# Expert MLP kernel: regrouped x loads, row-ordered xT columns, output eviction moved wholly to ScalarE, and trimmed semaphores in the hand-written section

A Trainium2 kernel in Tile, reviewed for correctness before it was run.

## The reference

~~~python
import numpy as np
def setup_inputs():
    n_experts, capacity, hidden, expert_hidden = 8, 256, 512, 2048
    return {
        "x": np.random.randn(n_experts, capacity, hidden).astype(np.float32),
        "w1": np.random.randn(n_experts, hidden, expert_hidden).astype(np.float32),
        "w2": np.random.randn(n_experts, expert_hidden, hidden).astype(np.float32),
        "b1": np.random.randn(n_experts, expert_hidden).astype(np.float32),
        "b2": np.random.randn(n_experts, hidden).astype(np.float32),
    }
def reference(x: np.ndarray, w1: np.ndarray, w2: np.ndarray,
              b1: np.ndarray, b2: np.ndarray) -> np.ndarray:
    h = np.matmul(x, w1) + b1[:, np.newaxis, :]
    h = np.maximum(h, 0)
    return (np.matmul(h, w2) + b2[:, np.newaxis, :]).astype(np.float32)
import numpy as _np_drawn
_drawn = setup_inputs
def setup_inputs():
    _np_drawn.random.seed(5911908)
    return _drawn()
~~~

## The kernel before

This version passed the check below.

~~~python
from contextlib import ExitStack
import concourse.bass as bass
import concourse.tile as tile
from concourse import bass_utils, mybir
from concourse._compat import with_exitstack
@with_exitstack
def kernel_body(
    ctx: ExitStack,
    tc: tile.TileContext,
    x: bass.AP,
    w1: bass.AP,
    w2: bass.AP,
    b1: bass.AP,
    b2: bass.AP,
    out: bass.AP,
):
    nc = tc.nc
    fp32 = mybir.dt.float32
    fp16 = mybir.dt.float16
    relu = mybir.ActivationFunctionType.Relu
    PE = mybir.EngineType.PE
    E, T, H = x.shape
    M = w1.shape[2]
    P = 128
    nTB = T // P
    nKC = H // P
    nJ = M // P
    half = nJ // 2
    TURN = half - 1
    B = 32
    nB = P // B
    LAG = 3
    NW = 3
    NPH = 4
    GROUPS = {0: 4, 4: 2}
    HALVED = (E - 2, E - 1)
    X_LOADS = {2: 2, 4: 4}
    group_of = {first + i: (first, n) for first, n in GROUPS.items() for i in range(n)}
    def sbuf(name, shape, dtype):
        return ctx.enter_context(nc.sbuf_tensor(name, shape, dtype))
    def sem(name):
        return ctx.enter_context(nc.semaphore(name=name))
    ones1 = sbuf("ones1", [1, P], fp16)
    warm = sbuf("warm", [1, P], fp16)
    b2_sb = sbuf("b2_sb", [1, (LAG + E) * H], fp16)
    b1_rows = sbuf("b1_rows", [E * nB, M // nB], fp32)
    b1T = sbuf("b1T", [P, nJ * B + nB - 1], fp32)
    w1_sb = sbuf("w1_sb", [P, NW * nKC * M], fp16)
    w2_sb = sbuf("w2_sb", [P, NW * nJ * H], fp16)
    xT = sbuf("xT", [P, 2 * nKC * T], fp16)
    hT = sbuf("hT", [P, (LAG + 1) * nJ * T], fp16)
    x32 = [sbuf(f"x32_{e}", [P, nTB, H], fp32) for e in range(2)]
    x16 = {}
    for e in range(2):
        x16[e] = (sbuf(f"x_{e}", [P, nTB, H], fp16), 0, nTB)
    x_group = {}
    for first, n in X_LOADS.items():
        R = n * T // P
        x_group[first] = sbuf(f"x_{first}", [P, R, H], fp16)
        for i in range(n):
            x16[first + i] = (x_group[first], i * (P // n), R)
    results = {}
    for first, n in GROUPS.items():
        t = sbuf(f"out_{first}", [P, n * nTB, H], fp32)
        for i in range(n):
            results[first + i] = t
    results[E - 2], results[E - 1] = x32
    ph = ctx.enter_context(nc.psum_tensor("ph", [P, NPH, H], fp32))
    po = ctx.enter_context(nc.psum_tensor("po", [P, 2 * nTB * H], fp32))
    landed = {}
    def load(engine, key, **kw):
        landed[key] = sem(f"d_{key}")
        engine.dma_start(**kw).then_inc(landed[key], 16)
    s_b1 = sem("b1T")
    s_xT = sem("xT")
    s_ph = sem("ph")
    s_credit = sem("ph_free")
    s_po = sem("po")
    s_out = [sem(f"out{tb}") for tb in range(nTB)]
    s_go = sem("weights")
    s_last = sem("last_stores")
    nc.vector.sem_inc(s_last, 16 * len(HALVED))
    s_first = sem("first_loads")
    def transposes(e):
        t, p0, R = x16[e]
        n = R // nTB
        if e >= 2:
            first = max(f for f in X_LOADS if f <= e)
            nc.vector.wait_ge(landed[f"x{first}"], 16)
            nc.vector.wait_ge(s_ph, nJ * (e - 1))
        mine = xT[:, e % 2 * nKC * T : (e % 2 + 1) * nKC * T].rearrange("p (kc t) -> p kc t", kc=nKC)
        last = None
        for g in range(T // R // B):
            src = t[p0 + B * g : p0 + B * (g + 1)]
            for b in range(nB):
                block = src[:, :, b * (H // nB) : (b + 1) * (H // nB)].rearrange(
                    "p (n tb) (i kc) -> p tb kc n i", tb=nTB, kc=nKC)
                dst = mine[b * B : (b + 1) * B].rearrange(
                    "p kc (tb g i n) -> p tb g kc n i", tb=nTB, i=B, n=n)
                if n == 1:
                    last = nc.vector.transpose(out=dst[:, :, g, :, 0, :], in_=block[:, :, :, 0, :])
                    continue
                for tb in range(nTB):
                    last = nc.vector.transpose(out=dst[:, tb, g], in_=block[:, tb])
        return last
    nc.vector.memset(ones1[:], 1.0)
    tc.keep_in_program_order(nc.scalar.activation(out=warm[:], in_=ones1[:], func=relu).then_inc(s_first, 1))
    tc.keep_in_program_order(nc.scalar.dma_start(
        out=b1_rows[:], in_=b1.rearrange("e (b i) -> (e b) i", b=nB)))
    for e in range(2):
        tc.keep_in_program_order(nc.sync.dma_start(
            out=x32[e][:], in_=x[e].rearrange("(p tb) h -> p tb h", tb=nTB)))
    nc.vector.tensor_copy(out=x16[0][0][:], in_=x32[0][:])
    transposes(0)
    tc.keep_in_program_order(nc.scalar.copy(out=x16[1][0][:], in_=x32[1][:]))
    section = ctx.enter_context(ExitStack())
    by_hand = section.enter_context(tc.tile_critical(
        sync_engine=mybir.EngineType.SP, no_gpsimd_drain=True))
    def load_x(first):
        n = X_LOADS[first]
        R = n * T // P
        load(nc.gpsimd, f"x{first}", out=x_group[first][:],
             in_=x[first : first + n].rearrange("e (p r) h -> (e p) r h", r=R))
    def load_w1(e):
        if e >= NW:
            nc.gpsimd.wait_ge(s_ph, nJ * (e - NW + 1))
        at = e % NW * nKC * M
        load(nc.gpsimd, f"w1_{e}",
             out=w1_sb[:, at : at + nKC * M].rearrange("p (kc m) -> p kc m", kc=nKC),
             in_=w1[e].rearrange("(p kc) m -> p kc m", kc=nKC))
    def load_w2(e):
        if e >= NW:
            nc.gpsimd.wait_ge(s_po, nTB * (e - NW + 1))
        dst = w2_sb[:, e % NW * nJ * H : (e % NW + 1) * nJ * H].rearrange("p (j h) -> p j h", j=nJ)
        src = w2[e].rearrange("(p j) h -> p j h", j=nJ)
        cuts = (0, half, nJ) if e in HALVED else (0, nJ)
        for lo, hi in zip(cuts, cuts[1:]):
            load(nc.gpsimd, f"w2_{e}_{lo}", out=dst[:, lo:hi], in_=src[:, lo:hi])
    def flush(first):
        n = GROUPS[first]
        for tb in range(nTB):
            nc.gpsimd.wait_ge(s_out[tb], first + n)
        load(nc.gpsimd, f"out{first}", in_=results[first][:],
             out=out[first : first + n].rearrange("e (p r) h -> (e p) r h", r=n * nTB))
    nc.gpsimd.wait_ge(s_first, 1)
    load_w1(0)
    load(nc.gpsimd, "b2", out=b2_sb[:, LAG * H :],
         in_=b2.rearrange("e h -> (e h)").rearrange("(o f) -> o f", o=1))
    for s in range(1, E + LAG - 1):
        if s < E:
            if s in X_LOADS:
                load_x(s)
            load_w1(s)
        if s >= LAG:
            load_w2(s - LAG)
    load_w2(E - 1)
    tc.wait_critical_data_deps()
    for first in GROUPS:
        flush(first)
    nc.vector.sem_inc(s_last, -16 * len(HALVED))
    nc.vector.sem_inc(s_xT, 1)
    for b in range(nB):
        turned = nc.vector.transpose(
            out=b1T[b * B : (b + 1) * B, nB - 1 - b : nB - 1 - b + nJ * B],
            in_=b1_rows[:].rearrange("r (i j) -> r j i", j=nJ),
        )
    turned.then_inc(s_b1, 1)
    def evict(e, tb):
        engine = nc.vector if tb else nc.scalar
        copy = nc.vector.tensor_copy if tb else nc.scalar.copy
        first, n = group_of.get(e, (e, 1))
        rows = P // n
        at = (e - first) * rows
        engine.wait_ge(s_po, nTB * e + tb + 1)
        for k in range(n):
            bank = (e % 2 * nTB + tb) * H
            last = copy(out=results[e][at : at + rows, k * nTB + tb, :],
                        in_=po[k * rows : (k + 1) * rows, bank : bank + H])
        last.then_inc(s_out[tb], 1)
    for s in range(E + LAG):
        if s + 1 < E:
            transposes(s + 1).then_inc(s_xT, 1)
        if s >= LAG:
            evict(s - LAG, 1)
    nc.scalar.wait_ge(s_b1, 1)
    for s in range(E + LAG):
        if s < E:
            split = group_of.get(s, (s, 1))[1]
            if s > LAG:
                nc.scalar.wait_ge(s_po, nTB * (s - LAG))
            for j in range(nJ):
                mine = hT[:, s % (LAG + 1) * nJ * T : (s % (LAG + 1) + 1) * nJ * T]
                bias_at = j * B + s * nB + nB - 1
                nc.scalar.wait_ge(s_ph, nJ * s + j + 1)
                nc.scalar.activation(
                    out=mine.rearrange("p (tb j k i) -> p j tb k i", tb=nTB, j=nJ, k=split)[:, j],
                    in_=ph[:, j % NPH, 0:T].rearrange("p (tb i k) -> p tb k i", tb=nTB, k=split),
                    func=relu,
                    bias=b1T[:, bias_at : bias_at + 1],
                    scale=1.0,
                ).then_inc(s_credit, 1)
        if s >= LAG:
            evict(s - LAG, 0)
    for first in GROUPS:
        nc.scalar.wait_ge(landed[f"out{first}"], 16)
    def go(key, n=1):
        nc.sync.wait_ge(landed[key], 16)
        nc.sync.sem_inc(s_go, n)
    def store(e, p0, p1, engine):
        dst = out[e].rearrange("(p r) h -> p r h", r=nTB)
        engine.dma_start(out=dst[p0:p1], in_=results[e][p0:p1]).then_inc(s_last, 16)
    for s in range(E + LAG):
        if s == 0:
            nc.sync.wait_ge(landed["b2"], 16)
        if s < E:
            nc.sync.wait_ge(s_xT, s + 1)
            go(f"w1_{s}")
        e = s - LAG
        if e >= 2:
            for tb in range(nTB):
                nc.sync.wait_ge(s_out[tb], e - 1)
        if e >= 0 and e not in HALVED:
            go(f"w2_{e}_0", 2)
        elif e == E - 2:
            go(f"w2_{e}_0")
            go(f"w2_{e}_{half}")
        elif e == E - 1:
            go(f"w2_{e}_0")
            for tb in range(nTB):
                nc.sync.wait_ge(s_out[tb], e)
            store(E - 2, 0, P, nc.sync)
            go(f"w2_{e}_{half}")
    for tb in range(nTB):
        nc.sync.wait_ge(s_out[tb], E)
    store(E - 1, 0, P, nc.sync)
    nc.tensor.sem_inc(s_credit, NPH)
    def take(s, n=1):
        nc.tensor.wait_ge(s, n).then_inc(s, -n)
    def at(value, most):
        return nc.tensor.snap(value.with_bounds(min_val=0, max_val=most))
    with nc.Fori(0, E + LAG, 1, engines=[PE]) as s:
        nc.tensor.wait_ge(s_credit, NPH)
        w_at = at(s % NW * (nKC * M), (NW - 1) * nKC * M)
        with nc.tensor.If(s < E):
            x_at = at(s % 2 * (nKC * T), nKC * T)
            take(s_go)
            with nc.Fori(w_at, w_at + nJ, half, engines=[PE]) as w_from:
                w_from = w_from.with_bounds(min_val=0, max_val=(NW - 1) * nKC * M + half)
                for j in range(half):
                    for kc in range(nKC):
                        last = nc.tensor.matmul(
                            ph[:, j % NPH, 0:T],
                            w1_sb[:, bass.ds(w_from + (kc * M + j), P, nJ)],
                            xT[:, bass.ds(x_at + kc * T, T)],
                            start=(kc == 0),
                            stop=(kc == nKC - 1),
                        )
                        if kc == 0:
                            last.wait_op(s_credit, j + 1, "sem-ge")
                    last.then_inc(s_ph, 1)
                nc.tensor.sem_inc(s_credit, -half)
        with nc.tensor.If(s >= LAG):
            h_at = at((s + 1) % (LAG + 1) * (nJ * T), LAG * nJ * T)
            bank_at = at((s + 1) % 2 * (nTB * H), nTB * H)
            banks = [po[:, bass.ds(bank_at + tb * H, H)] for tb in range(nTB)]
            def second(tb, h_from, w2_from, j, stop=False):
                return nc.tensor.matmul(
                    banks[tb],
                    hT[:, bass.ds(h_from + (tb * nJ + j) * P, P)],
                    w2_sb[:, bass.ds(w2_from + j * H, H)],
                    start=False,
                    stop=stop,
                )
            nc.tensor.wait_ge(s_go, 1)
            for tb in range(nTB):
                nc.tensor.matmul(banks[tb], ones1[:], b2_sb[:, bass.ds(s * H, H)], start=True, stop=False)
            with nc.Fori(h_at, h_at + 2 * TURN * P, TURN * P, engines=[PE]) as h_from:
                h_from = h_from.with_bounds(min_val=0, max_val=LAG * nJ * T + TURN * P)
                w2_from = at((h_from - h_at) * (H // P) + w_at, ((NW - 1) * nJ + TURN) * H)
                nc.tensor.wait_ge(s_go, 1)
                for tb in range(nTB):
                    for j in range(TURN):
                        second(tb, h_from, w2_from, j)
                nc.tensor.sem_inc(s_go, -1)
            for tb in range(nTB):
                for j in range(2 * TURN, nJ):
                    last = second(tb, h_at, w_at, j, stop=(j == nJ - 1))
                last.then_inc(s_po, 1)
    section.close()
    landing = nc.scalar.sem_inc(s_first, 1).wait_op(s_last, 16 * len(HALVED), "sem-ge")
    tc.add_manual_dep(landing.ins, by_hand.name, mybir.DependencyInfo(
        mybir.DependencyClass.NoSync, mybir.DependencyReason.DATA), reason="behind the section")
_INS = ['x', 'w1', 'w2', 'b1', 'b2']
_OUTS = [((8, 256, 512), 'float32')]
def kernel(**inputs):
    import numpy as _np
    import concourse.bacc as _bacc
    import concourse.tile as _tile
    from concourse import mybir as _mybir
    from concourse.bass_utils import run_bass_kernel_spmd as _run
    nc = _bacc.Bacc("TRN2", target_bir_lowering=False, num_devices=1)
    arrays, args = {}, []
    for name in _INS:
        a = _np.ascontiguousarray(inputs[name])
        if a.dtype.kind in "iu":
            a = a.astype(_np.int64)
        arrays[f"in_{name}_dram"] = a
        args.append(nc.dram_tensor(f"in_{name}_dram", a.shape, _mybir.dt.from_np(a.dtype), kind="ExternalInput").ap())
    for i, (shape, dtype) in enumerate(_OUTS):
        dt = _mybir.dt.from_np(_np.dtype(dtype))
        args.append(nc.dram_tensor(f"out_{i}_dram", shape, dt, kind="ExternalOutput").ap())
    with _tile.TileContext(nc) as tc:
        kernel_body(tc, *args)
    r = _run(nc, [arrays], core_ids=[0])
    got = tuple(r.results[0][f"out_{i}_dram"] for i in range(len(_OUTS)))
    return got[0]
~~~

## The change

The change loads x for experts 2 to 5 in one DMA and for experts 6 and 7 in another. Where possible it transposes x with one VectorE instruction per block and row group, leaving xT columns in row order, and lets the ReLU activation's PSUM view put tokens back in the order the result tiles need. ScalarE now evicts both output banks of an expert with one copy per row group, so VectorE only transposes and a single `s_out` counts finished experts. Waits that other waits already imply are dropped, and the `b2` wait moves to the step that first uses it.

~~~diff
--- before.py
+++ after.py
@@ -33,9 +33,9 @@
     NW = 3
     NPH = 4
     GROUPS = {0: 4, 4: 2}
     HALVED = (E - 2, E - 1)
-    X_LOADS = {2: 2, 4: 4}
+    X_LOADS = {2: 4, 6: 2}
     group_of = {first + i: (first, n) for first, n in GROUPS.items() for i in range(n)}
     def sbuf(name, shape, dtype):
         return ctx.enter_context(nc.sbuf_tensor(name, shape, dtype))
     def sem(name):
@@ -75,34 +75,49 @@
     s_xT = sem("xT")
     s_ph = sem("ph")
     s_credit = sem("ph_free")
     s_po = sem("po")
-    s_out = [sem(f"out{tb}") for tb in range(nTB)]
+    s_out = sem("out")
     s_go = sem("weights")
     s_last = sem("last_stores")
-    nc.vector.sem_inc(s_last, 16 * len(HALVED))
+    nc.scalar.sem_inc(s_last, 16 * len(HALVED))
     s_first = sem("first_loads")
+    def rows_of(e):
+        return x16[e][2] // nTB, group_of.get(e, (e, 1))[1]
+    def by_row(e):
+        n, m = rows_of(e)
+        return n == 1 or m == 1 or n == m
+    def columns(e, ap):
+        n, m = rows_of(e)
+        if by_row(e) and n == m:
+            return ap.rearrange("p (k tb i) -> p tb k i", tb=nTB, k=m)
+        if by_row(e) and n > 1:
+            return ap.rearrange("p (n tb i) -> p tb i n", tb=nTB, n=n)
+        return ap.rearrange("p (tb i k) -> p tb k i", tb=nTB, k=m)
     def transposes(e):
         t, p0, R = x16[e]
         n = R // nTB
         if e >= 2:
             first = max(f for f in X_LOADS if f <= e)
-            nc.vector.wait_ge(landed[f"x{first}"], 16)
+            if e == first:
+                nc.vector.wait_ge(landed[f"x{first}"], 16)
             nc.vector.wait_ge(s_ph, nJ * (e - 1))
         mine = xT[:, e % 2 * nKC * T : (e % 2 + 1) * nKC * T].rearrange("p (kc t) -> p kc t", kc=nKC)
         last = None
         for g in range(T // R // B):
             src = t[p0 + B * g : p0 + B * (g + 1)]
             for b in range(nB):
-                block = src[:, :, b * (H // nB) : (b + 1) * (H // nB)].rearrange(
-                    "p (n tb) (i kc) -> p tb kc n i", tb=nTB, kc=nKC)
-                dst = mine[b * B : (b + 1) * B].rearrange(
-                    "p kc (tb g i n) -> p tb g kc n i", tb=nTB, i=B, n=n)
-                if n == 1:
-                    last = nc.vector.transpose(out=dst[:, :, g, :, 0, :], in_=block[:, :, :, 0, :])
+                block = src[:, :, b * (H // nB) : (b + 1) * (H // nB)]
+                dst = mine[b * B : (b + 1) * B]
+                if by_row(e):
+                    last = nc.vector.transpose(
+                        out=dst.rearrange("p kc (r g i) -> p g kc r i", r=R, i=B)[:, g],
+                        in_=block.rearrange("p r (i kc) -> p kc r i", kc=nKC))
                     continue
                 for tb in range(nTB):
-                    last = nc.vector.transpose(out=dst[:, tb, g], in_=block[:, tb])
+                    last = nc.vector.transpose(
+                        out=dst.rearrange("p kc (tb g i n) -> p tb g kc n i", tb=nTB, i=B, n=n)[:, tb, g],
+                        in_=block.rearrange("p (n tb) (i kc) -> p tb kc n i", tb=nTB, kc=nKC)[:, tb])
         return last
     nc.vector.memset(ones1[:], 1.0)
     tc.keep_in_program_order(nc.scalar.activation(out=warm[:], in_=ones1[:], func=relu).then_inc(s_first, 1))
     tc.keep_in_program_order(nc.scalar.dma_start(
@@ -137,10 +152,9 @@
         for lo, hi in zip(cuts, cuts[1:]):
             load(nc.gpsimd, f"w2_{e}_{lo}", out=dst[:, lo:hi], in_=src[:, lo:hi])
     def flush(first):
         n = GROUPS[first]
-        for tb in range(nTB):
-            nc.gpsimd.wait_ge(s_out[tb], first + n)
+        nc.gpsimd.wait_ge(s_out, first + n)
         load(nc.gpsimd, f"out{first}", in_=results[first][:],
              out=out[first : first + n].rearrange("e (p r) h -> (e p) r h", r=n * nTB))
     nc.gpsimd.wait_ge(s_first, 1)
     load_w1(0)
@@ -156,52 +170,46 @@
     load_w2(E - 1)
     tc.wait_critical_data_deps()
     for first in GROUPS:
         flush(first)
-    nc.vector.sem_inc(s_last, -16 * len(HALVED))
-    nc.vector.sem_inc(s_xT, 1)
+    nc.scalar.sem_inc(s_last, -16 * len(HALVED))
     for b in range(nB):
         turned = nc.vector.transpose(
             out=b1T[b * B : (b + 1) * B, nB - 1 - b : nB - 1 - b + nJ * B],
             in_=b1_rows[:].rearrange("r (i j) -> r j i", j=nJ),
         )
     turned.then_inc(s_b1, 1)
-    def evict(e, tb):
-        engine = nc.vector if tb else nc.scalar
-        copy = nc.vector.tensor_copy if tb else nc.scalar.copy
+    def evict(e):
         first, n = group_of.get(e, (e, 1))
         rows = P // n
         at = (e - first) * rows
-        engine.wait_ge(s_po, nTB * e + tb + 1)
+        banks = po[:, e % 2 * nTB * H : (e % 2 + 1) * nTB * H].rearrange("p (tb h) -> p tb h", tb=nTB)
+        nc.scalar.wait_ge(s_po, nTB * (e + 1))
         for k in range(n):
-            bank = (e % 2 * nTB + tb) * H
-            last = copy(out=results[e][at : at + rows, k * nTB + tb, :],
-                        in_=po[k * rows : (k + 1) * rows, bank : bank + H])
-        last.then_inc(s_out[tb], 1)
-    for s in range(E + LAG):
-        if s + 1 < E:
-            transposes(s + 1).then_inc(s_xT, 1)
-        if s >= LAG:
-            evict(s - LAG, 1)
+            last = nc.scalar.copy(out=results[e][at : at + rows, k * nTB : (k + 1) * nTB, :],
+                                  in_=banks[k * rows : (k + 1) * rows])
+        last.then_inc(s_out, 1)
+    for e in range(1, E):
+        transposes(e).then_inc(s_xT, 1)
     nc.scalar.wait_ge(s_b1, 1)
     for s in range(E + LAG):
         if s < E:
-            split = group_of.get(s, (s, 1))[1]
             if s > LAG:
                 nc.scalar.wait_ge(s_po, nTB * (s - LAG))
             for j in range(nJ):
                 mine = hT[:, s % (LAG + 1) * nJ * T : (s % (LAG + 1) + 1) * nJ * T]
                 bias_at = j * B + s * nB + nB - 1
                 nc.scalar.wait_ge(s_ph, nJ * s + j + 1)
+                view = columns(s, ph[:, j % NPH, 0:T])
                 nc.scalar.activation(
-                    out=mine.rearrange("p (tb j k i) -> p j tb k i", tb=nTB, j=nJ, k=split)[:, j],
-                    in_=ph[:, j % NPH, 0:T].rearrange("p (tb i k) -> p tb k i", tb=nTB, k=split),
+                    out=mine.rearrange("p (tb j k i) -> p j tb k i", tb=nTB, j=nJ, k=view.shape[2])[:, j],
+                    in_=view,
                     func=relu,
                     bias=b1T[:, bias_at : bias_at + 1],
                     scale=1.0,
                 ).then_inc(s_credit, 1)
         if s >= LAG:
-            evict(s - LAG, 0)
+            evict(s - LAG)
     for first in GROUPS:
         nc.scalar.wait_ge(landed[f"out{first}"], 16)
     def go(key, n=1):
         nc.sync.wait_ge(landed[key], 16)
@@ -209,30 +217,28 @@
     def store(e, p0, p1, engine):
         dst = out[e].rearrange("(p r) h -> p r h", r=nTB)
         engine.dma_start(out=dst[p0:p1], in_=results[e][p0:p1]).then_inc(s_last, 16)
     for s in range(E + LAG):
-        if s == 0:
+        if s == LAG:
             nc.sync.wait_ge(landed["b2"], 16)
         if s < E:
-            nc.sync.wait_ge(s_xT, s + 1)
+            if s:
+                nc.sync.wait_ge(s_xT, s)
             go(f"w1_{s}")
         e = s - LAG
         if e >= 2:
-            for tb in range(nTB):
-                nc.sync.wait_ge(s_out[tb], e - 1)
+            nc.sync.wait_ge(s_out, e - 1)
         if e >= 0 and e not in HALVED:
             go(f"w2_{e}_0", 2)
         elif e == E - 2:
             go(f"w2_{e}_0")
             go(f"w2_{e}_{half}")
         elif e == E - 1:
             go(f"w2_{e}_0")
-            for tb in range(nTB):
-                nc.sync.wait_ge(s_out[tb], e)
+            nc.sync.wait_ge(s_out, e)
             store(E - 2, 0, P, nc.sync)
             go(f"w2_{e}_{half}")
-    for tb in range(nTB):
-        nc.sync.wait_ge(s_out[tb], E)
+    nc.sync.wait_ge(s_out, E)
     store(E - 1, 0, P, nc.sync)
     nc.tensor.sem_inc(s_credit, NPH)
     def take(s, n=1):
         nc.tensor.wait_ge(s, n).then_inc(s, -n)
~~~

## The check

The check is the build for the chip, then a run in the instruction-level simulator with its race detector on. The run must end, and the outputs must be finite and agree with the reference within bounds. The ways it can end:

A. it passes
B. a data race: two accesses to the same memory (SBUF, PSUM or DRAM) that nothing orders, a PSUM bank conflict among them
C. a semaphore race: a wait that different increments can meet, or an increment or clear that is not ordered with a wait and can change what the wait sees
D. deadlock or hang: instructions wait on each other for ever, whether the build finds the cycle, the simulator stops, or the run times out
E. NaN or inf turns up in an output or on the way
F. wrong values: finite, but they differ from the reference by more than the check allows
G. a read of memory that was never written or still holds another tile's data, or an access out of bounds
H. the build refuses the kernel: no space, an operand or instruction that the hardware rules do not allow, or a check of the builder such as low-precision accumulation
I. the chip stops the program with an error

## The review, before the run

Sizes: E=8, T=256, nTB=2, nKC=4, nJ=16, LAG=3. `rows_of` gives (n,m) = (1,4) for experts 0–1, (4,4) for 2–3, (4,2) for 4–5 and (2,1) for 6–7. Only experts 4–5 fail `by_row`.

**Token layout (riskiest for values).** `evict` and the stores need position (tb,k,i) of hT to hold token t = i·2m + 2k + tb.
- Experts 0–1: xT column c = tb·128 + pp with t = 2pp + tb. The view `(tb i k)`, k=4, gives pp = 4i + k, so t = 8i + 2k + tb. Correct.
- Experts 2–3: R=8, g=1, c = 32r + pp, t = 8pp + r. The view `(k tb i)` gives r = 2k + tb, pp = i. Correct.
- Experts 4–5: the old path, c = tb·128 + 4pp + nn, t = 8pp + 2nn + tb. View k=2 gives t = 4i + 2k + tb. Correct.
- Experts 6–7: R=4, g=2, c = 64r + pp, t = 4pp + r. The view `(n tb i) -> tb i n` has shape [P,2,64,2]. `k=view.shape[2]` is 64 with inner 2, so position 2i + n holds t = 4i + 2n + tb, which is twice the position plus tb. Correct.

Hidden order is unchanged: partition 32b+i, chunk kc holds h = 4(32b+i)+kc, matching the w1 load. On the `by_row` path the transpose operands are [32,4,R,32] on both sides, with three free dimensions as before. Every xT and hT column is written.

**x loads.** `x_2` is [128,8,512] and `x_6` is [128,4,512], so total SBUF is unchanged. p0 is a multiple of 32. Waiting on `landed` only at `e == first` suffices because VectorE is in order.

**xT.** Reuse is guarded by `wait_ge(s_ph, nJ * (e - 1))`. Handoff for s≥1 goes through `s_xT >= s`, SP, then `s_go`. Increments now come only from experts 1–7, so the counts match.

**Expert 0's xT deserves the least trust.** Its explicit `s_xT` increment is gone, and SP runs `go("w1_0")` with no xT wait. Order rests on `sync_engine=mybir.EngineType.SP` and `tc.wait_critical_data_deps()`, which precedes all SP, PE, ACT and DVE code in the section. xT is written before the section and read inside it, so it is one of those dependencies. VectorE already relied on the same mechanism for `b1_rows` in the passing version.

**b2.** SP waits for it at s==LAG, before w1_3's go. PE's fourth take needs that go, and the bias matmul comes later still.

**po.** `evict(e)` waits for `s_po >= 2(e+1)`, so both banks are complete. PE rewrites that parity at e+2, after SP's `wait_ge(s_out, e - 1)`, which becomes e+1 there: evict(e) is done. VectorE no longer touches PSUM. One ScalarE read covers 1024 fp32 over two banks; the Trainium skill's Advanced Engine Details allows a multi-bank read. Partition starts are multiples of 32.

**hT and ph.** Slot s%4 is rewritten after `s_po >= 2(s-3)`, meaning expert s−4 was consumed. Credits are unchanged.

**s_out.** One ScalarE increment per expert, in order. The flushes wait for 4 and 6, and SP waits up to 8. All are reached.

**s_last.** The +32, the −32 and the final wait are now all on ScalarE. The first has no dependency and comes first. Both stores follow `s_out` waits, hence the −32, so only the two +16s can meet the last wait.

**Deadlock.** ACT step s needs PE step s. PE's second layer needs `s_out` only from ACT step s−2 and, at s = 10, from ACT step s−1. GpSimd issues x_6 after a w1_5 wait of `s_ph >= 48`. The `w2_7` load waits for `s_po >= 10`, before both flushes. SP's store of expert 6 needs only PE step 9. No cycle appears.

**Numerics.** Dtypes and accumulation order are unchanged. x32 is reused as output long after its conversion to fp16.

Chances: A 0.82, B 0.06, C 0.03, D 0.02, E 0.01, F 0.03, G 0.01, H 0.02, I 0.00.

Forecast: A.

## The result

The version passed the check. It also gave the right result on a Trainium2 chip.

## Why

The run settles that no access was flagged as a race and that the values match. The reasons below are read from the code.

**Token order.** Each expert must place token i·2m + 2k + tb at position (tb, k, i) of hT, because `evict` and the output DMAs undo exactly that order. The new path for experts 2–3 writes xT with `(r g i)`, so token 8·pp + r sits in column 32r + pp. The view `"p (k tb i) -> p tb k i"` reads it back with r = 2k + tb. Experts 6–7 use `"p (n tb i) -> p tb i n"`, and the output takes its split from `k=view.shape[2]`, which is 64 with an inner run of 2. Position 2i + n then holds token 4i + 2n + tb, as the store needs. Experts 4–5 load eight rows but store in a group of two, so `by_row` is false and they keep the old transposes.

A slip here gives finite but permuted rows. Had `columns` returned the `(tb i k)` view for experts 2–3, tokens would have landed in the wrong output rows with nothing unordered.

**Expert 0's xT.** Its own `s_xT` increment is gone, and SP waits only `if s:`. The write lies before the section, and all SP, PE, ACT and DVE code of the section follows `tc.wait_critical_data_deps()`. The race detector reported nothing for PE's first read. Which generated wait makes the link is not printed.

**xT from expert 1 on.** The count now starts at 1 for expert 1, and SP waits `nc.sync.wait_ge(s_xT, s)`. Keeping the old `s + 1` would have asked for 8 at s = 7, where only seven increments exist. SP would then have waited for ever.

**`s_go` as a counter.** When PE reaches the bias matmul of expert e at step s = e + 3, it has taken s + 1 counts for w1 (for s < 8) and 2e for earlier w2 loads. SP has posted exactly that many before w2_e, so `nc.tensor.wait_ge(s_go, 1)` there can only be met by the go for w2_e. SP posts it after `nc.sync.wait_ge(s_out, e - 1)`, so evict(e − 2) has finished with that pair of po banks. For experts 6 and 7 a threshold of e − 2 would have let PE overwrite banks still being copied. For experts 2 to 5 PE's `nc.tensor.wait_ge(s_credit, NPH)` at the top of step e + 3 already implies that eviction, because ScalarE runs evict(e − 2) before the activations of expert e + 2.

**b2.** Before step 3 SP posts only three goes. PE's fourth take needs the go that follows `nc.sync.wait_ge(landed["b2"], 16)`, and the first bias matmul comes later still. Moving the wait one step further would have left that first read without a `b2` wait of its own.

**Eviction on ScalarE.** `nc.scalar.wait_ge(s_po, nTB * (e + 1))` covers both banks before one copy reads them. The old scalar wait, nTB·e + 1 for tb = 0, would have covered only the first bank. One increment of `s_out` per expert gives 8 in all, which matches the last SP wait; the flushes need 4 and 6.

**Dropped load waits.** VectorE takes experts in order, so the wait at `if e == first:` also covers the later experts of the same load.

None of these slips was run. The evidence also does not separate the parts of the change, since they were run only together.

## On a chip

A simulator pass is no proof for the chip, where the Trainium skill's PSUM page says PSUM bank collisions return wrong data and an error status rather than a stall. Here the result reports a right answer on a Trainium2 chip. No number of chip runs is shown, so rarer orderings rest on the semaphore counts in the code and, for expert 0's xT, on the waits that Tile generates.

## The review in hindsight

The forecast was right. The deciding step was working out the token map for each of the four (n, m) pairs, because a wrong view would have given finite values and left no access unordered, so reading for races or deadlock would not have exposed it. It also picked out expert 0's xT as the least trusted place and closed it with `tc.wait_critical_data_deps()`, noting that VectorE already relied on the same mechanism for `b1_rows`.

There is one real gap. For po it says only that PE rewrites the banks "after SP's `wait_ge(s_out, e - 1)`". PE does not wait on `s_out`; it waits on the shared counter `s_go`. For experts 6 and 7, where `s_credit` no longer implies the eviction, the claim needs the count showing that PE's wait before the bias matmul cannot be met by an earlier go. The count holds, so the conclusion stands. The b2 line did make that count, by naming the fourth take.

## What to carry to other kernels

When a change reorders columns in one stage and undoes it in another, write the token index as a formula for every group shape and compare it at the final store. When an explicit wait or increment is dropped, find the remaining chain from writer to reader and recount every threshold, including the first trip, whose handoff may rest on a different mechanism. Where several events share one counting semaphore, check that its increments come in a fixed order or that the wait asks for their total, and show by totals which increments a given wait can be met by.
